# A change to a kernel

A Trainium2 kernel in Tile. Each change is traced through the code before it is run; then its result is given, and at the end why.

## The inputs

From the reference program:

~~~python
D_MODEL = 1024
BATCH = 1
SEQ = 256
DEPTH = 2
CTX_LEN = 256
GRID_W = 64
HEAD_DIM = 64
BRANCH_W = D_MODEL // 2
N_BRANCH = 4
NA_HEADS = BRANCH_W // HEAD_DIM
NA_WIN_H = 8
NA_WIN_W = 16
ROPE_THETA = 10000.0
ROPE_AXIS_DIM = HEAD_DIM // 2
ROPE_FREQS = ROPE_AXIS_DIM // 2
FNET_GROUPS = 4
FNET_GROUP_W = BRANCH_W // FNET_GROUPS
GMLP_CHUNK = 128
GMLP_GROUPS = 8
GMLP_GROUP_W = BRANCH_W // GMLP_GROUPS
HGRN_HEADS = 8
HGRN_DK = BRANCH_W // HGRN_HEADS
HGRN_DV = BRANCH_W // HGRN_HEADS
HGRN_CHUNK = 64
EPS = 1e-6
F_FLOOR = 1e-30
NEG_INF = -1e30
F32 = jnp.float32
IN_NAMES = ('a_q', 'a_k', 'a_v', 'a_g', 'b_x', 'b_g', 'c_u', 'c_v', 'c_g',
            'd_q', 'd_f_fwd', 'd_f_bwd', 'd_i', 'd_g', 'gate_0', 'gate_1', 'gate_2', 'gate_3')
IN_SIZES = (BRANCH_W,) * 14 + (D_MODEL,) * N_BRANCH
IN_W = 14 * BRANCH_W + N_BRANCH * D_MODEL
kernel_name = 'hybrid_gated_branch_flow_block'
_drawn_inputs = setup_inputs
def setup_inputs(seed: int = 0) -> dict:
    key = jax.random.key(seed)
    ks = jax.random.split(key, 18)
    def nrm(k, shape, scale):
        return jax.random.normal(k, shape, F32) * scale
    return {
        'x': nrm(ks[0], (BATCH, SEQ, D_MODEL), 1.0),
        'c': nrm(ks[1], (BATCH, D_MODEL), 1.0),
        'ctx': nrm(ks[2], (BATCH, CTX_LEN, D_MODEL), 1.0),
        'c_ctx': nrm(ks[3], (D_MODEL,), 1.0),
        'w_ada': nrm(ks[4], (DEPTH, D_MODEL, 3 * D_MODEL), D_MODEL ** -0.5),
        'b_ada': nrm(ks[5], (DEPTH, 3 * D_MODEL), 0.02),
        'g_pre': 1.0 + nrm(ks[6], (DEPTH, D_MODEL), 0.02),
        'g_post': 1.0 + nrm(ks[7], (DEPTH, D_MODEL), 0.02),
        'w_in': nrm(ks[8], (DEPTH, D_MODEL, IN_W), D_MODEL ** -0.5),
        'na_rpb': nrm(ks[9], (DEPTH, NA_HEADS, 2 * NA_WIN_H - 1, 2 * NA_WIN_W - 1), 0.5),
        'fnet_w': nrm(ks[10], (DEPTH, FNET_GROUPS, FNET_GROUP_W, FNET_GROUP_W), FNET_GROUP_W ** -0.5),
        'gmlp_norm_g': 1.0 + nrm(ks[11], (DEPTH, BRANCH_W), 0.02),
        'gmlp_ws': nrm(ks[12], (DEPTH, GMLP_GROUPS, GMLP_CHUNK, GMLP_CHUNK), GMLP_CHUNK ** -0.5),
        'gmlp_bs': 1.0 + nrm(ks[13], (DEPTH, GMLP_GROUPS, GMLP_CHUNK), 0.02),
        'hgrn_lb_logits': nrm(ks[14], (DEPTH, 2, BRANCH_W), 0.5),
        'hgrn_norm_g': 1.0 + nrm(ks[15], (DEPTH, BRANCH_W), 0.02),
        'w_branch': nrm(ks[16], (DEPTH, N_BRANCH, BRANCH_W, D_MODEL), BRANCH_W ** -0.5),
        'w_out': nrm(ks[17], (DEPTH, D_MODEL, D_MODEL), D_MODEL ** -0.5),
    }
def setup_inputs(seed=0):
    import zlib
    import numpy as np
    out = dict(_drawn_inputs(seed))
    spreads = {}
    factors = {'g_post': 3.794,
     'gmlp_norm_g': 22.497,
     'gmlp_bs': 22.401,
     'hgrn_norm_g': 29.742,
     'na_rpb': 8.0}
    for name, (base, spread) in spreads.items():
        noise = np.random.default_rng([zlib.crc32(name.encode()), seed]).standard_normal(out[name].shape)
        drawn = base * np.exp(spread * noise) if base else spread * noise
        out[name] = jnp.asarray(drawn.astype(out[name].dtype))
    for name, factor in factors.items():
        out[name] = (out[name] * factor).astype(out[name].dtype)
    return out
~~~

## The kernel

This version passes the check below. Parts that the changes do not touch are left out, as marked.

~~~python
import heapq
from contextlib import ExitStack
import numpy as np
import concourse.bass as bass
import concourse.tile as tile
from concourse import mybir
from concourse._compat import with_exitstack
F32 = mybir.dt.float32
F32R = mybir.dt.float32r
BF16 = mybir.dt.bfloat16
I32 = mybir.dt.int32
U8 = mybir.dt.uint8
AF = mybir.ActivationFunctionType
ALU = mybir.AluOpType
AX = mybir.AxisListType
D = 1024
NK = 8
EPS = 1e-6
NLEV = 6
NSLOT = 16
NFIRST = 5
AHEAD = 1
LATEM = 6
EARLYW = (6,)
NAMES = ['a_q', 'a_k', 'a_v', 'a_g', 'b_x', 'b_g', 'c_u', 'c_v', 'c_g', 'd_q', 'd_f_fwd', 'd_f_bwd', 'd_i', 'd_g']
TGROUPS = ['a_v', 'c_v', 'd_i']
MGROUPS = [n for n in NAMES if n not in TGROUPS]
def V(ap, off, dims):
    part = list(ap.ap)[0]
    return bass.AP(tensor=ap.tensor, offset=ap.offset + off, ap=[list(part)] + [list(d) for d in dims])
def bc(ap, n):
    dims = [list(d) for d in list(ap.ap)]
    return bass.AP(tensor=ap.tensor, offset=ap.offset, ap=dims + [[0, n]])
class Clock:
    PARTS = 256
    def __init__(self, nc):
        self.nc = nc
        self.pe = self.act = self.dve = self.pool = self.sp = self.dma = 0.0
        self.ready = 0.0
        self.mode, self.table = (128, 128), None
        self.written, self.read, self.rings, self.last, self.over = {}, {}, {}, {}, set()
        self.port = dict(dve=0.0, pool=0.0)
    def places(self, ap):
        if ap.tensor.name not in self.rings:
            return []
        (step, np_), *dims = [list(d) for d in ap.ap]
        first, free = divmod(ap.offset, step) if step else (0, ap.offset)
        low = free + sum(min(0, s * (n - 1)) for s, n in dims)
        high = free + sum(max(0, s * (n - 1)) for s, n in dims)
        g = self.rings[ap.tensor.name][1]
        return [(ap.tensor.name, h, i) for h in range(first // 64, (first + np_ - 1) // 64 + 1)
                for i in range(low // g, high // g + 1)]
    def tile(self, ring, bufs, name, psum):
        held = self.rings.setdefault(ring, [])
        free = 0.0
        if len(held) >= bufs:
            free = self.last.get(held.pop(self.first(held)), 0.0)
        held.append(name)
        self.rings[name] = (free, 512 if psum else self.PARTS)
    def first(self, held):
        over = [i for i, name in enumerate(held) if name in self.over]
        return min(over, key=lambda i: self.last.get(held[i], 0.0)) if over else 0
    def free(self, place):
        ring, bufs = place
        held = self.rings.get(ring, [])
        return self.last.get(held[self.first(held)], 0.0) if len(held) >= bufs else 0.0
    def when(self, ins, outs, own):
        t = 0.0
# ... lines 69 to 81 left out
    def done(self, ins, outs, own, t):
        for ap in ins:
            for k in self.places(ap):
                self.read.setdefault(k, {})[own] = t
                self.last[k[0]] = t
        for ap in outs:
            for k in self.places(ap):
                self.written[k] = t, own
                self.read.pop(k, None)
                self.last[k[0]] = t
    def product(self, out, lhsT, rhs, cost):
        mode = tuple(32 if n <= 32 else 64 if n <= 64 else 128 for n in (lhsT.shape[0], lhsT.free_size()))
        t = self.when([(lhsT, 0.1), (rhs, 0.0)], [out], "pe")
        if mode != self.mode:
            self.pe += 0.23 if mode == (128, 128) else 0.09
            self.mode = mode
        self.pe = max(self.pe, t) + cost / 1000
        self.done([lhsT, rhs], [out], "pe", self.pe + 0.16)
        self.ready = max(self.ready, self.pe + 0.16)
    def matmul(self, out, lhsT, rhs, **kw):
        self.nc.tensor.matmul(out, lhsT=lhsT, rhs=rhs, **kw)
        n, m = rhs.free_size(), lhsT.free_size()
        if lhsT.dtype == F32R:
            c = n / 2.4 + 13.5
        else:
            both = (4 if m <= 32 else 2 if m <= 64 else 1) * (2 if lhsT.shape[0] <= 64 else 1)
            c = 2 * max(2 * n / 2.4 / both, 110 if both == 1 else 20 if both == 4 and m > 32 else 30 if both == 2 else 10)
        self.product(out, lhsT, rhs, c)
    def transpose(self, out, in_, identity):
        self.nc.tensor.transpose(out, in_, identity)
        self.product(out, in_, identity, 110)
class Eng:
    OUT = ("out", "accum_out")
    def __init__(self, clock, eng, name):
        self._c, self._e, self._n = clock, eng, name
    def __getattr__(self, op):
        f = getattr(self._e, op)
        def call(*a, **k):
# ... lines 120 to 124 left out
            ins = [x for what, x in aps if what not in self.OUT] + (outs if op == "copy_predicated" else [])
            psum = any(x.tensor.name in c.rings and c.rings[x.tensor.name][1] == 512 for x in ins)
            out = outs[0]
            n = max(x.free_size() for x in ins + outs[:1])
# ... lines 129 to 135 left out
            if me == "act":
                t = 0.83 * n + 95 + (90 if "accum_out" in k else 0)
                func = k.get("func", a[2] if len(a) > 2 else None)
                if func in (AF.Sigmoid, AF.Exp) and func != c.table:
                    c.table, t = func, t + 1290
            elif me == "pool":
                t = (2.16 if op == "tensor_tensor" else 1.2) * n + 190
            else:
                fast = op in ("tensor_scalar", "tensor_copy") and not psum
                t = (0.53 if fast else 1.045) * n + 66 + (80 if "accum_out" in k else 0)
            start = max(getattr(c, me), c.when([(x, 0) for x in ins], outs, me))
            two = not psum and (len(ins) > 1 and ins[1].free_size() > 1 or me == "dve" and fast)
            if two and me in c.port and op != "copy_predicated":
                start = max(start, max(v for k, v in c.port.items() if k != me))
                c.port[me] = start + t / 1000
# ... lines 151 to 155 left out
class Tiles:
    def __init__(self, clock, pool, bufs, psum=False, known=True):
        self.c, self.p, self.bufs, self.psum, self.known = clock, pool, bufs, psum, known
    def tile(self, shape, dt, name, tag=None, bufs=None):
        t = self.p.tile(shape, dt, name=name, **({"tag": tag} if tag else {}), **({"bufs": bufs} if bufs else {}))
        own = t[tuple(slice(None) for _ in shape)].tensor.name
        self.c.tile((id(self), tag if self.known else own), bufs or self.bufs, own, self.psum)
        return t
class Order:
    LAG, NEAR, BUSY, RAWS = 0.1, 0.3, 0.6, 3
    def __init__(self, clock, dma, prepare):
        self.c, self.dma, self.prepare = clock, dma, prepare
        self.heap, self.n, self.open = [], 0, set()
        self.units, self.raw, self.ready = [], [], {}
        self.flight = {"w": 0, "v": 0, "s": 0, "a": 0}
        self.room = {"w": 4, "v": 1, "s": 1, "a": 3}
    def spawn(self, name, gen):
        self.open.add(name)
        heapq.heappush(self.heap, (self.c.ready + self.LAG, self.n, name, gen))
        self.n += 1
    def step(self):
# ... lines 177 to 179 left out
        try:
            next(gen)
        except StopIteration:
            self.open.discard(name)
# ... lines 184 to 188 left out
    def tick(self):
        self.load()
        while self.heap and self.heap[0][0] <= self.c.pe:
            self.step()
            self.load()
    def need(self, *names):
        for name in names:
            while any(o == name or o.startswith(name + ".") for o in self.open):
                self.step()
                self.load()
    def load(self, force=False):
        keep = self.c.ready
        while self.transfer(force) or any(self.advance(item, force) for item in self.raw):
            if force:
                break
        self.c.ready = keep
    def transfer(self, force):
        if not self.units or len(self.raw) >= self.RAWS:
            return False
        u = self.units[0]
        if not force and u["kind"] in "wv" and self.c.free(self.place) > self.c.pe + self.NEAR:
            return False
        self.units.pop(0)
        self.raw.append(dict(u=u, raw=self.dma(u), gen=None, ask=None))
        return True
    def advance(self, item, force):
# ... lines 215 to 223 left out
        eng, at = item["ask"]
        if not force and eng and (getattr(c, eng) > c.pe + self.BUSY or at() > max(c.pe, getattr(c, eng)) + self.NEAR):
            return False
        try:
            item["ask"] = next(item["gen"])
        except StopIteration as e:
            self.ready[u["key"]] = e.value
            self.raw.remove(item)
            self.c.over.add(item["raw"].tensor.name)
        return True
    def take(self, key):
        while key not in self.ready:
            n = len(self.raw) + len(self.units), [id(i["ask"]) for i in self.raw]
            self.load(True)
            assert n != (len(self.raw) + len(self.units), [id(i["ask"]) for i in self.raw]), key
        return self.ready.pop(key)
    def release(self, kind="w"):
        self.flight[kind] -= 1
    def run(self, tasks):
        for t in tasks:
            self.c.ready = self.c.pe
            for what in t:
                if what is not None:
                    self.need(*what)
                self.c.ready = self.c.pe
                self.tick()
        while self.heap:
            self.step()
@with_exitstack
def block(ctx: ExitStack, tc: tile.TileContext, a: dict, out: bass.AP):
    nc = tc.nc
    ck = Clock(nc)
    def pool(name, bufs, known=True, **kw):
        return Tiles(ck, ctx.enter_context(tc.tile_pool(name=name, bufs=bufs, **kw)), bufs, "space" in kw, known)
    cst = pool("cst", 1, False)
    res = pool("res", 1, False)
    wp = pool("wp", 4)
    slot = pool("slot", NSLOT, False)
# ... lines 262 to 265 left out
    PS = bass.MemoryType.PSUM
    pp = pool("pp", 3, space=PS)
    psm = pool("psm", 3, space=PS)
    phg = pool("phg", 1, space=PS)
    mm, transpose = ck.matmul, ck.transpose
    act, dve, gps = Eng(ck, nc.scalar, "act"), Eng(ck, nc.vector, "dve"), Eng(ck, nc.gpsimd, "pool")
    sync = Eng(ck, nc.sync, "sp")
    def ps_big(name):
        return pp.tile([128, 512], F32, name=name, tag="pp")
    def ps_sm(name):
        return psm.tile([128, 512], F32, name=name, tag="sm")
    def ps_hg(name):
        return phg.tile([128, 2, 512], F32, name=name, tag="hg")
    def big(shape, name, dt=F32):
        return slot.tile(shape, dt, name=name, tag="slot")
    def bigs(n, width, name, dt=F32, tags=None):
        per = n // len(tags) if tags else 1024 // width
        tiles = {}
        def at(i):
            if i // per not in tiles:
                shape, key = [128, min(per, n), width], f"{name}_{i // per}"
                tiles[i // per] = hg.tile(shape, dt, name=key, tag=tags[i // per]) if tags else big(shape, key, dt)
            return tiles[i // per][:, i % per, :]
        return at
    def const(key, shape, dt=F32):
        t = cst.tile(shape, dt, name="c_" + key)
        sync.dma_start(t, a[key])
        return t
    def rsqrt(v, shape, name):
        seed = sml.tile(shape, I32, name=name + "_i", tag="nwi")
        dve.tensor_scalar(out=seed, in0=v.bitcast(I32), scalar1=1, scalar2=None, op0=ALU.logical_shift_right)
        dve.tensor_scalar(out=seed, in0=seed, scalar1=-1.0, scalar2=float(0x5F3759DF), op0=ALU.mult, op1=ALU.add)
        y = sml.tile(shape, F32, name=name + "_y", tag="nwy")
        t = sml.tile(shape, F32, name=name + "_t", tag="nwt")
        src = seed.bitcast(F32)
        for i in range(3):
            if i:
                dve.scalar_tensor_tensor(out=t, in0=v, scalar=0.25 ** i, in1=src, op0=ALU.mult, op1=ALU.mult)
            else:
                dve.tensor_tensor(out=t, in0=src, in1=v, op=ALU.mult)
            dve.tensor_tensor(out=t, in0=t, in1=src, op=ALU.mult)
            dve.scalar_tensor_tensor(out=y, in0=t, scalar=-3.0, in1=src, op0=ALU.add, op1=ALU.mult)
            src = y
        return y
    def split(hi, lo, x, eng=None):
        act.activation(hi, x, AF.Copy)
        (eng or dve).tensor_tensor(out=lo, in0=x, in1=hi.bitcast(F32), op=ALU.subtract)
    cBox = []
    def dma(u):
        n = u["src"].free_size() * u["src"].shape[0] // 128
        if u["kind"] == "a":
            raw = big([128, n], u["key"])
        else:
            raw = wp.tile([128, n], F32, name=u["key"], tag="raw", bufs=3)
        sync.dma_start(raw, u["src"])
        return raw
    def prepare(u, raw):
        landed = lambda: ck.when([(raw, 0)], [], None)
        if u["kind"] == "v":
            for s in u["streams"]:
                yield "dve", landed
                junk = t2k.tile([128, 1024], BF16, name=u["key"] + "j", tag="t2k")
# ... lines 328 to 334 left out
        if u["kind"] == "s":
            nth = [key for key, _ in first].index(u["key"])
            if nth == NFIRST - 1:
                hl = hg.tile([128, 2, n], F32R, name=u["key"] + "hl", tag="Q")
                hi, lo = hl[:, 0, :], hl[:, 1, :]
            elif nth == NFIRST - 2:
                hi, lo = (hg.tile([128, n], F32R, name=u["key"] + x, tag=tag) for x, tag in (("h", "Sd"), ("l", "gs")))
            else:
                hi, lo = big([128, n], u["key"] + "h", F32R), big([128, n], u["key"] + "l", F32R)
        else:
            hi = wp.tile([128, n], F32R, name=u["key"] + "h", tag="whi", bufs=4)
            lo = wp.tile([128, n], F32R, name=u["key"] + "l", tag="wlo", bufs=4)
        yield "act", lambda: ck.when([(raw, 0)], [hi], "act")
        act.activation(hi, raw, AF.Copy)
        yield "dve", lambda: ck.when([(raw, 0), (hi, 0)], [lo], "dve")
        dve.tensor_tensor(out=lo, in0=raw, in1=hi.bitcast(F32), op=ALU.subtract)
        return hi, lo
    od = Order(ck, dma, prepare)
    od.place = (id(wp), "raw"), 3
    def unit(key, src, kind="w", **kw):
        od.units.append(dict(key=key, src=src.rearrange("p k c -> p (k c)"), kind=kind, **kw))
        return key
    hhi = res.tile([128, NK, 512], F32R, name="hhi")
    hlo = res.tile([128, NK, 512], F32R, name="hlo")
    def proj(ps, w, cols):
        hi, lo = w
        for k in range(NK):
            s = slice(k * 128, k * 128 + 128)
            mm(ps, lhsT=hi[:, s], rhs=hlo[:, k, cols], start=k == 0, stop=False)
            mm(ps, lhsT=lo[:, s], rhs=hhi[:, k, cols], start=False, stop=False)
            mm(ps, lhsT=hi[:, s], rhs=hhi[:, k, cols], start=False, stop=k == NK - 1)
            if k < NK - 1:
                yield
    scA = cst.tile([128, 2, 8], F32, name="scA")
    shB = cst.tile([128, 2, 8], F32, name="shB")
    def set_mod(l, sh, sc):
        for s in range(2):
            dve.tensor_tensor(out=shB[:, s, :], in0=sh[:, :, s], in1=bada[:, l, 0:8], op=ALU.add)
            dve.tensor_tensor(out=scA[:, s, :], in0=sc[:, :, s], in1=bada[:, l, 8:16], op=ALU.add)
            dve.scalar_tensor_tensor(out=scA[:, s, :], in0=scA[:, s, :], scalar=1.0, in1=gpre[:, l, :],
                                     op0=ALU.add, op1=ALU.mult)
    def cond_rows():
        cB = bigs(2, D, "cB")
        for s in range(2):
            sync.dma_start(cB(s), a["crow"][:, s, :].to_broadcast([128, D]))
            sg = big([128, D], "cBs")
            act.activation(sg, cB(s), AF.Sigmoid)
            dve.tensor_tensor(out=cB(s), in0=cB(s), in1=sg, op=ALU.mult)
        return cB
    def sum_rows(acc, name):
        ps = ps_sm(name + "ss")
        for t in range(acc.free_size() // 128):
            for j in range(0, 128, 32):
                mm(ps[j:j + 32, t:t + 1], lhsT=acc[:, t * 128 + j:t * 128 + j + 32], rhs=ones, start=True, stop=True)
        return ps
    def rms_rows(ps, nt, name):
        v = sml.tile([128, nt], F32, name=name + "v", tag="ss")
        dve.tensor_scalar(out=v, in0=ps[:, 0:nt], scalar1=1.0 / D, scalar2=EPS, op0=ALU.mult, op1=ALU.add)
        r = rsqrt(v, [128, nt], name)
        yield
        R = ps_sm(name + "R")[:, 0:nt * 128]
        for t in range(nt):
            mm(R[:, t * 128:t * 128 + 128], lhsT=r[:, t:t + 1].to_broadcast([128, 128]), rhs=eye8, start=True, stop=True)
        return R
    def residual(s, x, O, acc, name):
        over4 = lambda R: V(R, 0, [[0, 4], [1, 256]])
        R = yield from rms_rows(sum_rows(acc, name + "o"), 2, name + "o")
        for q in range(2):
            dve.tensor_tensor(out=O[q], in0=O[q], in1=over4(R), op=ALU.mult)
            dve.tensor_tensor(out=x[q], in0=x[q], in1=O[q], op=ALU.add)
            act.activation(O[q], x[q], AF.Square)
        dve.tensor_tensor(out=O[0], in0=O[0], in1=O[1], op=ALU.add)
        for n in (2, 1):
            dve.tensor_tensor(out=O[0][:, 0:n, :], in0=O[0][:, 0:n, :], in1=O[0][:, n:2 * n, :], op=ALU.add)
        yield
        R = yield from rms_rows(sum_rows(O[0][:, 0, :], name + "x"), 2, name + "x")
        for q in range(2):
            y = O[q]
            dve.tensor_tensor(out=y, in0=x[q], in1=over4(R), op=ALU.mult)
            for jj in range(4):
                scale_shift(4 * q + jj, s, y[:, jj, :])
    def scale_shift(k, s, y):
        cols = slice(s * 256, s * 256 + 256)
        act.activation(y, y, AF.Identity, scale=scA[:, s, k:k + 1], bias=shB[:, s, k:k + 1])
        split(hhi[:, k, cols], hlo[:, k, cols], y)
    cT = const("cT", [128, NK, 2])
    xF = [hg.tile([128, 4, 512], F32, name=f"xT{q}", tag=tag) for q, tag in enumerate("FK")]
    xT = [xF[q // 2][:, q % 2 * 2:q % 2 * 2 + 2, :] for q in range(4)]
    for q in range(4):
        sync.dma_start(xT[q], a["xT"][:, 2 * q:2 * q + 2].rearrange("p k s t -> p k (s t)"))
    eye = const("eye", [128, 128])
    bada = const("bada", [128, 2, 24])
    gpre = const("gpre", [128, 2, 8])
    sel = const("sel", [128, 2])
    bada1 = cst.tile([128, 8], F32, name="bada1")
    eye8 = cst.tile([128, 128], F32, name="eye8")
    gps.tensor_scalar(out=eye8, in0=eye, scalar1=-0.125, scalar2=None, op0=ALU.mult)
    ones = cst.tile([128, 1], F32, name="ones")
    gps.memset(ones, 1.0)
    def start(first, rest):
        cs = cst.tile([128, NK, 32], F32, name="cs")
        gps.memset(cs, 0.0)
        csig = cst.tile([128, NK, 2], F32, name="csig")
        act.activation(csig, cT, AF.Sigmoid)
        dve.tensor_tensor(out=cs[:, :, 0:2], in0=csig, in1=cT, op=ALU.mult)
        dve.tensor_scalar(out=bada1, in0=bada[:, 0, 8:16], scalar1=1.0, scalar2=None, op0=ALU.add)
        acc = big([128, 2, 512], "xacc")
        act.activation(acc, xT[0], AF.Square)
        for q in range(1, 4):
            sq = big([128, 2, 512], f"xq{q}")
            act.activation(sq, xT[q], AF.Square)
            dve.tensor_tensor(out=acc, in0=acc, in1=sq, op=ALU.add)
        dve.tensor_tensor(out=acc[:, 0, :], in0=acc[:, 0, :], in1=acc[:, 1, :], op=ALU.add)
        od.load()
        ss = sum_rows(acc[:, 0, :], "x0")
        def ada(j):
            ps = ps_sm(f"ada{j}")[:, 0:256]
            for half in range(2):
                w = od.take(f"wa{j}{half}")
                for k in range(4):
                    mm(ps[32 * k:32 * k + 32, :], lhsT=cs[:, 4 * half + k, :], rhs=w[:, k * 256:k * 256 + 256],
                       start=half == 0, stop=half == 1, skip_group_check=True)
                od.release("a")
                od.load()
            rows = t2k.tile([128, 256], F32, name=f"adarows{j}", tag="t1k", bufs=3)
            act.activation(rows, ps, AF.Copy)
            return rows
        rows = [ada(j) for j in range(AHEAD)]
        R = yield from rms_rows(ss, 4, "x0")
        places = [ps_big, ps_big, ps_big, ps_sm, ps_sm]
        gens = []
        def more(upto):
            for g in gens:
                while g[1] < upto:
                    next(g[0], None)
                    g[1] += 1
        for j in range(NK):
            dve.tensor_tensor(out=xT[j // 2][:, j % 2, :], in0=xT[j // 2][:, j % 2, :], in1=R, op=ALU.mult)
            if j + AHEAD < NK:
                rows.append(ada(j + AHEAD))
            tps = ps_hg(f"adaT{j}")[:, 0, :]
            for i in range(2):
                mm(tps[:, 2 * i:2 * i + 2], lhsT=rows[j][:, i * 128:i * 128 + 128], rhs=sel, start=True, stop=True)
            dve.tensor_scalar(out=shB[:, :, j], in0=tps[:, 0:2], scalar1=bada[:, 0, j:j + 1], scalar2=None, op0=ALU.add)
            dve.tensor_scalar(out=scA[:, :, j], in0=tps[:, 2:4], scalar1=bada1[:, j:j + 1], scalar2=gpre[:, 0, j:j + 1],
                              op0=ALU.add, op1=ALU.mult)
            for s in range(2):
                scale_shift(j, s, xT[j // 2][:, j % 2, s * 256:s * 256 + 256])
            if 1 <= j <= len(first):
                key, _ = first[j - 1]
                w = od.take(key)
                ps = places[j - 1]("first" + key)
                gens.append([proj(ps, w, slice(0, 512)), 0, ps])
            more(j)
        rest()
        for (gen, _, ps), (_, done) in zip(gens, first):
# ... lines 491 to 493 left out
    masks = cst.tile([128, NLEV, 64], U8, name="masks")
    biast = cst.tile([128, 5, 256], F32, name="biast")
    gps.memset(biast[:, 4, :], 0.0)
    lb1 = cst.tile([128, 8], F32, name="lb1")
    om1 = cst.tile([128, 8], F32, name="om1")
    gts = [cst.tile([128, 8, 2], F32, name=f"gt{l}") for l in range(2)]
    mod1 = cst.tile([128, 16, 2], F32, name="mod1")
    swap = [i ^ 16 for i in range(32)]
    def lower_bounds(lbl):
        lbt = sml.tile([128, 8], F32, name="lbt", bufs=1)
        lmx = sml.tile([128, 8], F32, name="lmx", bufs=1)
        le = sml.tile([128, 2, 8], F32, name="le", bufs=1)
        dve.tensor_tensor(out=lmx, in0=lbl[:, 0, :], in1=lbl[:, 1, :], op=ALU.max)
        for i in range(2):
            dve.tensor_tensor(out=le[:, i, :], in0=lbl[:, i, :], in1=lmx, op=ALU.subtract)
        act.activation(le, le, AF.Exp)
        dve.tensor_tensor(out=lbt, in0=le[:, 0, :], in1=le[:, 1, :], op=ALU.add)
# ... lines 511 to 513 left out
        dve.tensor_tensor(out=lb1, in0=le[:, 0, :], in1=le[:, 1, :], op=ALU.add)
        dve.tensor_tensor(out=lb1, in0=lb1, in1=le[:, 0, :], op=ALU.subtract)
        dve.tensor_scalar(out=lb1, in0=lb1, scalar1=0.0, scalar2=None, op0=ALU.max)
        dve.tensor_scalar(out=om1, in0=lb1, scalar1=-1.0, scalar2=1.0, op0=ALU.mult, op1=ALU.add)
    def layer(l, stream, first):
# ... lines 519 to 521 left out
        ns = nw // 2
        allc = slice(0, nQ)
        tasks = []
        hp = [slice(0, 64), slice(64, 128)]
        def munit(name, m):
            return unit(f"w{l}{name}{m}", a["win"][l, MGROUPS.index(name) * 4 + m])
        def task(f):
            tasks.append(f())
        def sig(ps, name):
            sg = t2k.tile([128, ps.free_size()], F32, name=name + "sg", tag="sg", bufs=2)
            act.activation(sg, ps, AF.Sigmoid)
            return sg
        def simple(key, name, done, cols=allc):
            if L0 and len(first) < NFIRST:
                od.units[-1]["kind"] = "s"
                first.append((key, done))
                return
            def f():
                w = od.take(key)
                ps = ps_big(name)[:, 0:cols.stop - cols.start]
                yield from proj(ps, w, cols)
                od.release()
                done(ps)
            task(f)
        hst = [{} for _ in range(2)]
        I = bigs(4, 512, f"I{l}")
        yDf = bigs(4, nQ, f"yD{l}")
        QT = ns * 512
        I_open = [True]
        def gate_done(m, d):
            def done(ps):
                st, j = hst[m // 2], m % 2
                if "F" not in st:
                    st["F"] = hg.tile([128, 2, 2, 2, 256], F32, name=f"F{l}{m}", tag="F")
                    st["K"] = hg.tile([128, 2, 2, 2, 256], F32, name=f"K{l}{m}", tag="K")
                F, K = st["F"][:, 1 - d, :, j, :], st["K"][:, d, :, j, :]
                ps = ps.rearrange("p (s t) -> p s t", s=2)
                act.activation(F, ps, AF.Sigmoid)
                act.activation(K, ps, AF.Sigmoid, scale=-1.0)
                if not L0:
                    c = slice(d * 4 + m, d * 4 + m + 1)
                    dve.tensor_scalar(out=F, in0=F, scalar1=om1[:, c], scalar2=lb1[:, c], op0=ALU.mult, op1=ALU.add)
                    dve.tensor_scalar(out=K, in0=K, scalar1=om1[:, c], scalar2=None, op0=ALU.mult)
                dve.tensor_scalar(out=F, in0=F, scalar1=1e-30, scalar2=None, op0=ALU.max)
            return done
        def query_done(m):
            def done(ps):
                st = hst[m // 2]
                if "Q" not in st:
                    st["Q"] = hg.tile([128, 2, ns, 2, 256], F32, name=f"Q{l}{m}", tag="Q")
                act.activation(st["Q"][:, 0, :, m % 2, :], ps.rearrange("p (s t) -> p s t", s=ns), AF.Copy)
                if m % 2:
                    K, Q = st["K"], st["Q"]
                    dve.tensor_tensor(out=V(Q, QT, [[1, QT]]), in0=V(K, 0, [[1, QT]]), in1=V(K, 1024, [[1, QT]]), op=ALU.add)
            return done
        def dgate_done(m):
            def done(ps):
                st = hst[m // 2]
                sg = sig(ps, f"dg{l}{m}")
                if "gs" not in st:
                    st["gs"] = hg.tile([128, 2, nQ], F32, name=f"gs{l}{m}", tag="gs")
                dve.scalar_tensor_tensor(out=st["gs"][:, m % 2, :], in0=ps, scalar=hng[:, l, m:m + 1], in1=sg,
                                         op0=ALU.mult, op1=ALU.mult)
                if m % 2:
                    od.spawn(f"D{l}.{m // 2}", hgrn(m // 2, **st))
            return done
        def hgrn_proj(g):
            for m in (2 * g, 2 * g + 1):
                for d, name in enumerate(('d_f_fwd', 'd_f_bwd')):
                    simple(munit(name, m), f"z{name}{l}{m}", gate_done(m, d), slice(0, 512))
            for m in (2 * g, 2 * g + 1):
                simple(munit('d_q', m), f"q{l}{m}", query_done(m))
            for m in (2 * g, 2 * g + 1):
                simple(munit('d_g', m), f"dg{l}{m}", dgate_done(m))
        def toks(name, dst, tts):
            keys = [unit(f"w{l}{name}{u}", a["wtk"][l, TGROUPS.index(name), u]) for u in range(4)]
            def f():
                pss = []
                for u, key in enumerate(keys):
                    hi, lo = od.take(key)
                    for n, tt in enumerate(tts):
                        if u == 0:
                            pss.append((ps_sm if n == 3 else ps_big)(f"{name}{l}{tt}"))
                        c = slice(tt * 128, tt * 128 + 128)
                        for k in range(2 * u, 2 * u + 2):
                            s = slice(k % 2 * 512, k % 2 * 512 + 512)
                            mm(pss[n], lhsT=hlo[:, k, c], rhs=hi[:, s], start=k == 0, stop=False)
                            mm(pss[n], lhsT=hhi[:, k, c], rhs=lo[:, s], start=False, stop=False)
                            mm(pss[n], lhsT=hhi[:, k, c], rhs=hi[:, s], start=False, stop=k == NK - 1)
                            yield
                        if u == 3:
# ... lines 613 to 616 left out
        def head_sums(ps, x, n):
            for w in range(n):
                for j in range(0, 128, 32):
                    mm(ps[j:j + 32, 2 * w:2 * w + 2], lhsT=x[:, w * 128 + j:w * 128 + j + 32], rhs=hsel, start=True, stop=True)
        def hgrn(g, F, K, Q, gs):
            n_ = f"h{l}{g}"
            nW = QT // 128
            Sd = hg.tile([128, 2, nW, 64], F32, name=n_ + "Sd", tag="Sd")
            def products(name, keys, queries):
                ps = ps_hg(n_ + name)
                for W in range(nW):
                    for p in range(2):
                        for i in range(2):
                            mm(ps[hp[p], i, W * 64:W * 64 + 64], lhsT=keys(hp[i], W, p), rhs=queries(hp[i], W, p),
                               start=True, stop=True)
                return ps[:, :, 0:nW * 64].rearrange("p i (w t) -> p i w t", t=64)
            flat = lambda x, d, c: V(x, d * QT + c, [[1, 64]])
# ... lines 634 to 637 left out
            S = V(F, 0, [[nW * 128, 2], [128, nW], [1, 128]])
            tot, NB, h = F, 1024, 1
            turns = lambda step, n: [d for d in ([2 * h, n // (2 * h)], [step + h, 2], [1, h]) if d[1] > 1]
            for lev in range(NLEV + 1):
                ki = big([128, QT], n_ + f"ki{lev}")
                act.activation(V(ki, 0, [[2 * h, QT // (2 * h)], [h, 2], [1, h]]), V(K, 0, turns(1024, QT)), AF.Copy)
                yield
# ... lines 645 to 658 left out
                nt = (hs.tile([128, 2, NB // 2], F32, name=n_ + f"t{lev}", tag=f"tot{lev}") if lev > 1
                      else t2k.tile([128, 2, NB // 2], F32, name=n_ + "t1", tag="t2k") if lev
# ... lines 661 to 690 left out
            st = t2k.tile([128, 2, 2, 2, 64], F32, name=n_ + "st", tag="t2k")
# ... lines 692 to 722 left out
            v = sml.tile([128, nw * 4], F32, name=n_ + "v", tag="v8")
# ... lines 724 to 734 left out
        def new_y(name):
            return bigs(4, nQ, f"yh{name}{l}", F32R), bigs(4, nQ, f"yl{name}{l}", F32R)
        def rope(src, dst, name):
            sh = t2k.tile([128, 256], F32, name=name + "sh", tag="t1k", bufs=3)
            dve.stream_shuffle(sh, src, swap)
            dve.tensor_tensor(out=sh, in0=sh, in1=sinT, op=ALU.mult)
            dve.tensor_tensor(out=dst, in0=src, in1=cosT, op=ALU.mult)
            dve.tensor_tensor(out=dst, in0=dst, in1=sh, op=ALU.add)
        def attention(m, qkt, Vt, ag, y2):
# ... lines 744 to 751 left out
            for qt in range(2):
# ... lines 753 to 758 left out
                for i in range(2):
                    n_, n = f"a{l}{m}{i}{qt}", 2 * qt + i
                    P = t2k.tile([128, 512], F32, name=n_ + "P", tag="P", bufs=4)
                    mx = sml.tile([128, 1], F32, name=n_ + "mx", tag="mx")
# ... lines 763 to 765 left out
                    nm = sml.tile([128, 1], F32, name=n_ + "nm", tag="nm")
# ... lines 767 to 769 left out
            for P, nm in Pq:
                sm = sml.tile([128, 1], F32, name=f"a{l}{m}sm", tag="smx")
# ... lines 772 to 785 left out
            if L0:
# ... lines 787 to 794 left out
                for ps in pss:
                    nm = sml.tile([128, 2], F32, name=f"a{l}{m}cnm", tag="cnm")
                    sm = sml.tile([128, 2], F32, name=f"a{l}{m}csm", tag="csm")
                    dve.tensor_reduce(out=nm, in_=ps.rearrange("p (a b) -> p a b", a=2), axis=AX.X, op=ALU.max, negate=True)
                    P = t2k.tile([128, 512], F32, name=f"a{l}{m}cP", tag="P", bufs=4)
# ... lines 800 to 832 left out
            y = t2k.tile([128, nQ], F32, name=f"ya{l}{m}", tag="t2k")
            dve.tensor_tensor(out=y, in0=ops, in1=ag, op=ALU.mult)
            split(y2[0](m), y2[1](m), y)
        def attention_gates():
            sa = bigs(4, nQ, f"sa{l}")
            for m in range(4):
                def done(ps, m=m):
                    sg = sig(ps, f"ag{l}{m}")
                    dve.tensor_tensor(out=sa(m), in0=ps, in1=sg, op=ALU.mult)
                simple(munit('a_g', m), f"ag{l}{m}", done)
            y2 = new_y('A')
            return y2, lambda: attention_tasks(sa, y2)
        def attention_tasks(sa, y2):
            Vt = bigs(4, 512, f"V{l}")
            toks('a_v', Vt, range(4))
            for m in range(4):
                kq, kk = munit('a_q', m), munit('a_k', m)
                def f(m=m, kq=kq, kk=kk):
                    yield (f"A{l}.{m - 2}",)
                    QK = big([128, 1024], f"QK{l}{m}")
                    q, k = QK[:, 0:nQ], QK[:, 512:1024]
                    QR = t2k.tile([128, 512], F32, name=f"QR{l}{m}", tag="QR", bufs=2)
# ... lines 855 to 870 left out
        def fourier_weights(ab):
            for q in range(2):
                aps = ps_sm(f"f{l}{q}ab")
                for g in range(2):
                    for i in range(2):
                        c = g * 256 + i * 128
                        mm(aps[:, c:c + 128], lhsT=dftc[:, i * 128:i * 128 + 128], rhs=wf[:, 2 * q + g, :], start=True, stop=True)
                act.activation(ab[:, 2 * q:2 * q + 2, :].rearrange("p a b -> p (a b)"), aps, AF.Copy)
            if L0:
                sync.dma_start(wf, a["wf"][1])
            yield
        def fourier(q, ab, z, sg, y2):
# ... lines 883 to 908 left out
            for b in range(n // 2):
# ... lines 910 to 914 left out
                y = t2k.tile([128, 512], F32, name=n_ + "y", tag="t2k")
# ... lines 916 to 921 left out
        def silu_held(ps, name):
            sg = sig(ps, name)
            sh = t2k.tile([128, nQ], F32, name=name + "sh", tag="sh", bufs=2)
            dve.tensor_tensor(out=sh, in0=ps, in1=sg, op=ALU.mult)
            return sh
        ab = []
        def fourier_begin():
            ab.append(big([128, 4, 256], f"f{l}AB"))
            od.spawn(f"B{l}.w", fourier_weights(ab[0]))
# ... lines 931 to 936 left out
                    def f(q=q, g=g, kx=kx, box=box):
                        w = od.take(kx)
                        ps = ps_big(f"bx{l}{q}{g}")[:, 0:nQ]
                        yield from proj(ps, w, allc)
                        od.release()
                        if g == 0:
                            box["z"] = big([128, 2, nQ], f"z{l}{q}")
                        act.activation(box["z"][:, g, :], ps, AF.Copy)
# ... lines 945 to 947 left out
                    def f(q=q, g=g, kg=kg, box=box):
                        w = od.take(kg)
                        ps = ps_big(f"bg{l}{q}{g}")[:, 0:nQ]
                        yield from proj(ps, w, allc)
                        od.release()
                        if g == 0:
                            box["sh"] = big([128, 2, nQ], f"sb{l}{q}")
                        sg = sig(ps, f"bg{l}{q}{g}")
                        dve.tensor_tensor(out=box["sh"][:, g, :], in0=ps, in1=sg, op=ALU.mult)
                        if g:
                            od.spawn(f"B{l}.{q}", fourier(q, ab[0], box["z"], box["sh"], y2))
                    task(f)
            return y2
        def gmlp_tasks():
            vn = bigs(nw, 512, f"vn{l}")
            toks('c_v', vn, range(nw))
            def mix():
# ... lines 965 to 967 left out
                ss = sml.tile([128, nw], F32, name=f"vss{l}", tag="vss")
                for t in range(nw):
                    sq = t2k.tile([128, 512], F32, name=f"vsq{l}", tag="t2k")
# ... lines 971 to 989 left out
            for m in range(4):
                kg, ku = munit('c_g', m), munit('c_u', m)
                def f(m=m, kg=kg, ku=ku):
# ... lines 993 to 1003 left out
                    y = t2k.tile([128, nQ], F32, name=n_ + "y", tag="t2k")
# ... lines 1005 to 1012 left out
        G = sml.tile([128, 2, 8], F32, name=f"gg{l}", tag="gg", bufs=2)
        def merge(r, y2, need, fill=(), turn=1, ms=range(8), cols=allc):
            fill, pair = list(fill), [None]
            n = cols.stop - cols.start
# ... lines 1017 to 1071 left out
        def merge_tokens(r, y2, need, turn=1):
            for u in range(2):
# ... lines 1074 to 1097 left out
                task(f)
        def turned(u):
            for j in (4 * u, 4 * u + 2):
                ps = ps_sm(f"mt{j}")
                for k in range(2):
                    for tt in range(2):
                        transpose(ps[:, k * 256 + tt * 128:k * 256 + tt * 128 + 128],
                                  mT(tt)[:, (j + k) * 128:(j + k) * 128 + 128], eye)
                split(V(mh(j), 0, [[1, 512]]), V(ml(j), 0, [[1, 512]]), ps)
            yield
        def across(ps_of, src_of, dst, rhs):
            for u in range(2):
                ps = ps_sm(ps_of + str(u))
                for j in range(4):
                    if rhs is None:
                        transpose(ps[:, j * 128:j * 128 + 128], src_of(4 * u + j), eye)
                    else:
                        mm(ps[:, j * 128:j * 128 + 128], lhsT=src_of(4 * u + j), rhs=rhs, start=True, stop=True)
                act.activation(dst[:, u * 512:u * 512 + 512], ps, AF.Copy)
        xt = None if L0 else bigs(2, 1024, "xt")
        Gr = None if L0 else bigs(1, 1024, "Gr")
        def residual_rows(x):
            for tt in range(2):
                across(f"xt{tt}", lambda j: x[j // 4][:, j % 4, tt * 128:tt * 128 + 128], xt(tt), None)
                yield
        def gate_rows():
            across("Gr", lambda j: G[:, 0, j:j + 1].to_broadcast([128, 128]), Gr(0), eye8)
            yield
        def finish_tokens():
            keys = [[unit(f"wo{l}{u}{q}", a["wot"][u, q]) for q in range(4)] for u in range(2)]
            def f():
                O = bigs(2, 1024, "Ot")
                ss = sml.tile([128, 2, 2], F32, name="oss", tag="oss", bufs=1)
                yield ("M.0", "Gr")
                for u in range(2):
                    pss = []
                    for q in range(4):
                        if u == 0 and q == 2:
                            yield ("M.1",)
                        for tt in token_product(pss, keys[u][q], q, 3, (mh, ml), f"o{u}"):
                            if tt is not None:
                                c = slice(u * 512, u * 512 + 512)
                                sq = t2k.tile([128, 512], F32, name=f"osq{u}{tt}", tag="t2k")
# ... lines 1141 to 1143 left out
                for tt in range(2):
                    v = sml.tile([128, 1], F32, name=f"ov{tt}", tag="ov")
# ... lines 1146 to 1154 left out
        def finish(s):
            keys = [unit(f"wo{l}{s}{j}", a["wout"][l, j]) for j in range(8)]
            def f():
# ... lines 1158 to 1160 left out
                O = [big([128, 4, 256], f"O{l}{s}{q}") for q in range(2)]
                acc = t2k.tile([128, 256], F32, name=f"oacc{l}{s}", tag="oacc", bufs=2)
                c = slice(s * 256, s * 256 + 256)
                for j in range(8):
# ... lines 1165 to 1174 left out
                    sq = acc if j == 0 else t2k.tile([128, 256], F32, name=f"osq{l}", tag="t1k", bufs=3)
# ... lines 1176 to 1183 left out
        def then(f):
            def g():
                f()
                yield
            task(g)
        def wait(*names):
            def g():
                yield names
            task(g)
        def gates():
            for s in range(ns):
                dve.tensor_tensor(out=G[:, s, :], in0=gts[l][:, :, s], in1=bada[:, l, 16:24], op=ALU.add)
                dve.tensor_tensor(out=G[:, s, :], in0=G[:, s, :], in1=gpost[:, l, :], op=ALU.mult)
# ... lines 1197 to 1251 left out
    T = layer(0, stream, first)
# ... lines 1253 to 1264 left out
    def rest():
        m32 = big([128, NLEV, 64], "m32", I32)
        sync.dma_start(m32, a["masks"])
        dve.tensor_copy(masks, m32)
        for t, key in late_consts:
            sync.dma_start(t, a[key])
        sync.dma_start(wf, a["wf"][0])
        lower_bounds(lbl)
    def later(key, shape):
        t = cst.tile(shape, F32, name="c_" + key)
        late_consts.append((t, key))
        return t
# ... lines 1277 to 1286 left out
    wf = cst.tile([128, 4, 128], F32, name="wf")
# ... lines 1288 to 1323 left out
    ada = g["w_ada"]
# ... lines 1325 to 1331 left out
    cols = np.concatenate([np.arange(512) + 512 * NAMES.index(n) for n in MGROUPS] + [np.arange(7168, 11264)])
    o["win"] = c(win[:, :, cols].reshape(2, 8, 128, 76, 128).transpose(0, 3, 2, 1, 4))
    cols = np.concatenate([np.arange(512) + 512 * NAMES.index(n) for n in TGROUPS])
# ... lines 1335 to 1346 left out
    bias = np.where(valid, g["na_rpb"][:, :, ri, ci], f(-1e30))
# ... lines 1348 to 1356 left out
def kernel(**inputs):
# ... lines 1358 to 1361 left out
    for name, v in _layout(inputs).items():
        arrays["in_" + name] = v
        args[name] = nc.dram_tensor("in_" + name, v.shape, mybir.dt.from_np(v.dtype), kind="ExternalInput").ap()
    out = nc.dram_tensor("out", (2, 128, 1024), F32, kind="ExternalOutput").ap()
# ... lines 1366 to 1370 left out
~~~

## The check

Each version is built for the chip and then run in the instruction-level simulator with its race detector on. The run must end, and the outputs must be finite and agree with the reference within bounds. A version can fail by a data race, a semaphore race, a deadlock, NaN or inf, wrong values, a read of memory that it has not written, or a refusal by the build. The simulator fills memory that was never written with NaN and refuses most reads of bytes that still belong to an earlier tile. Tile gives a tile its slot at its first write; tiles of one tag take their slots in the order in which the code first writes them, while other ready work may be reordered; a deadlock over slots is found when the kernel is built.

## Change 1, to the kernel above

~~~diff
--- before.py
+++ after.py
@@ -19,7 +19,6 @@
 NLEV = 6
 NSLOT = 16
 NFIRST = 5
-AHEAD = 1
 LATEM = 6
 EARLYW = (6,)
 NAMES = ['a_q', 'a_k', 'a_v', 'a_g', 'b_x', 'b_g', 'c_u', 'c_v', 'c_g', 'd_q', 'd_f_fwd', 'd_f_bwd', 'd_i', 'd_g']
@@ -408,15 +407,14 @@
             dve.tensor_tensor(out=O[0][:, 0:n, :], in0=O[0][:, 0:n, :], in1=O[0][:, n:2 * n, :], op=ALU.add)
         yield
         R = yield from rms_rows(sum_rows(O[0][:, 0, :], name + "x"), 2, name + "x")
-        for q in range(2):
-            y = O[q]
-            dve.tensor_tensor(out=y, in0=x[q], in1=over4(R), op=ALU.mult)
-            for jj in range(4):
-                scale_shift(4 * q + jj, s, y[:, jj, :])
-    def scale_shift(k, s, y):
-        cols = slice(s * 256, s * 256 + 256)
-        act.activation(y, y, AF.Identity, scale=scA[:, s, k:k + 1], bias=shB[:, s, k:k + 1])
-        split(hhi[:, k, cols], hlo[:, k, cols], y)
+        for k in range(NK):
+            conditioned(k, s, x[k // 4][:, k % 4, :], R, O[k // 4][:, k % 4, :])
+    def conditioned(k, s, x, R, y):
+        hi, lo = (h[:, k, s * 256:s * 256 + 256] for h in (hhi, hlo))
+        shift = shB[:, s, k:k + 1]
+        dve.scalar_tensor_tensor(out=y, in0=x, scalar=scA[:, s, k:k + 1], in1=R, op0=ALU.mult, op1=ALU.mult)
+        act.activation(hi, y, AF.Identity, bias=shift)
+        dve.scalar_tensor_tensor(out=lo, in0=y, scalar=shift, in1=hi.bitcast(F32), op0=ALU.add, op1=ALU.subtract)
     cT = const("cT", [128, NK, 2])
     xF = [hg.tile([128, 4, 512], F32, name=f"xT{q}", tag=tag) for q, tag in enumerate("FK")]
     xT = [xF[q // 2][:, q % 2 * 2:q % 2 * 2 + 2, :] for q in range(4)]
@@ -438,15 +436,16 @@
         act.activation(csig, cT, AF.Sigmoid)
         dve.tensor_tensor(out=cs[:, :, 0:2], in0=csig, in1=cT, op=ALU.mult)
         dve.tensor_scalar(out=bada1, in0=bada[:, 0, 8:16], scalar1=1.0, scalar2=None, op0=ALU.add)
-        acc = big([128, 2, 512], "xacc")
-        act.activation(acc, xT[0], AF.Square)
-        for q in range(1, 4):
+        ss = ps_sm("x0ss")
+        for q in range(4):
             sq = big([128, 2, 512], f"xq{q}")
             act.activation(sq, xT[q], AF.Square)
-            dve.tensor_tensor(out=acc, in0=acc, in1=sq, op=ALU.add)
-        dve.tensor_tensor(out=acc[:, 0, :], in0=acc[:, 0, :], in1=acc[:, 1, :], op=ALU.add)
+            for k in range(2):
+                for t in range(4):
+                    for j in range(0, 128, 32):
+                        mm(ss[j:j + 32, t:t + 1], lhsT=sq[:, k, t * 128 + j:t * 128 + j + 32], rhs=ones,
+                           start=q + k + t == 0, stop=q == 3 and k == 1, skip_group_check=True)
         od.load()
-        ss = sum_rows(acc[:, 0, :], "x0")
         def ada(j):
             ps = ps_sm(f"ada{j}")[:, 0:256]
             for half in range(2):
@@ -459,8 +458,18 @@
             rows = t2k.tile([128, 256], F32, name=f"adarows{j}", tag="t1k", bufs=3)
             act.activation(rows, ps, AF.Copy)
             return rows
-        rows = [ada(j) for j in range(AHEAD)]
-        R = yield from rms_rows(ss, 4, "x0")
+        def turned(j):
+            tps = ps_hg(f"adaT{j}")[:, 0, :]
+            for i in range(2):
+                mm(tps[:, 2 * i:2 * i + 2], lhsT=rows[j][:, i * 128:i * 128 + 128], rhs=sel, start=True, stop=True)
+            dve.tensor_scalar(out=shB[:, :, j], in0=tps[:, 0:2], scalar1=bada[:, 0, j:j + 1], scalar2=None, op0=ALU.add)
+            dve.tensor_scalar(out=scA[:, :, j], in0=tps[:, 2:4], scalar1=bada1[:, j:j + 1], scalar2=gpre[:, 0, j:j + 1],
+                              op0=ALU.add, op1=ALU.mult)
+        roots = rms_rows(ss, 4, "x0")
+        next(roots)
+        rows = [ada(0)]
+        turned(0)
+        R = yield from roots
         places = [ps_big, ps_big, ps_big, ps_sm, ps_sm]
         gens = []
         def more(upto):
@@ -469,17 +478,14 @@
                     next(g[0], None)
                     g[1] += 1
         for j in range(NK):
-            dve.tensor_tensor(out=xT[j // 2][:, j % 2, :], in0=xT[j // 2][:, j % 2, :], in1=R, op=ALU.mult)
-            if j + AHEAD < NK:
-                rows.append(ada(j + AHEAD))
-            tps = ps_hg(f"adaT{j}")[:, 0, :]
-            for i in range(2):
-                mm(tps[:, 2 * i:2 * i + 2], lhsT=rows[j][:, i * 128:i * 128 + 128], rhs=sel, start=True, stop=True)
-            dve.tensor_scalar(out=shB[:, :, j], in0=tps[:, 0:2], scalar1=bada[:, 0, j:j + 1], scalar2=None, op0=ALU.add)
-            dve.tensor_scalar(out=scA[:, :, j], in0=tps[:, 2:4], scalar1=bada1[:, j:j + 1], scalar2=gpre[:, 0, j:j + 1],
-                              op0=ALU.add, op1=ALU.mult)
+            if j:
+                turned(j)
             for s in range(2):
-                scale_shift(j, s, xT[j // 2][:, j % 2, s * 256:s * 256 + 256])
+                c = slice(s * 256, s * 256 + 256)
+                x = xT[j // 2][:, j % 2, c]
+                conditioned(j, s, x, R[:, c], x)
+            if j + 1 < NK:
+                rows.append(ada(j + 1))
             if 1 <= j <= len(first):
                 key, _ = first[j - 1]
                 w = od.take(key)
~~~

### Trace

1. Hunks in order.
 - Constant `AHEAD` is removed.
 - `residual` tail: the `over4(R)` multiply plus `scale_shift` becomes eight `conditioned(k, s, ...)` calls. These touch `O`, `x`, `R` (PSUM, tag "sm"), `scA`, `shB`, `hhi` and `hlo`.
 - `scale_shift` is replaced by `conditioned`: one DVE product with `scA` and `R`, one ScalarE write of `hi`, one DVE write of `lo`.
 - `start`, sums: `xacc` and its adds go. Four `xq{q}` slot tiles feed one-column matmuls accumulating into `ss`, a "sm" tile.
 - `start`, middle: `turned(j)` is factored out, using `phg`. `rms_rows` is stepped by `next(roots)`, then `ada(0)`, `turned(0)`, `yield from roots`.
 - `start`, loop: the separate `xT *= R` is gone. The order in a trip is now `turned(j)`, `conditioned(j, 0/1)`, `ada(j + 1)`, then the `first` projections.

2. `AHEAD`: its printed uses were `range(AHEAD)` and `j + AHEAD` in `start`, and both are deleted. `rows = [ada(0)]` and `ada(j + 1)` stand in their place, so no name is left undefined in the printed lines.

3. Are the operands of `conditioned` legal and equal in value?
 - `y = (x * scA) * R`; one tensor is in SBUF, one in PSUM, and the scalar is a [128,1] SBUF column. The Trainium skill allows VectorE one PSUM tensor input, so this is legal.
 - Then `hi = round(y + shift)` and `lo = (y + shift) - hi`. The old code had x·R·scA + shift, so this is the same function up to rounding.
 - In `residual`, `R` is 256 wide (`nt` = 2), and `x[k // 4][:, k % 4, :]` is taken as the matching 256 columns. `O[0][:, 0, :]` is read by `sum_rows` before `conditioned(0, ...)` overwrites it, and Tile orders that write after the read.
 - In `start`, `R[:, c]` has c = 0:256 or 256:512 of a 512-wide `R`, and `x` is updated in place element for element. The values close.

4. Do the sums over `ss` accumulate properly? The flag is `start=q + k + t == 0`.
 - First trip, q=0, k=0, t=0: j = 0, 32, 64, 96 each issue with start, output `ss[j:j+32, 0:1]`. M is 32, so each clears the bits of the bank in its own quadrant only.
 - t=1, 2, 3 at q=0, k=0: no start; bits at columns 1 to 3 are clear, so each overwrites and sets its bit. No start is issued in that quadrant afterwards.
 - Middle trip, q=1, k=1, t=2: the bit is set and the product adds.
 - Last, q=3, k=1, t=3: stop. Each column gets 4 × 2 = 8 products, one per k tile of the 1024 rows. Row j+p of column t is token t·128 + j + p, the old layout. PE order keeps the starts ahead of the rest. This closes at the start flag's t term.

5. Does stepping `rms_rows` by hand break the generator? `next(roots)` runs `v` and `rsqrt` and stops at the bare `yield`. `yield from roots` resumes after it and receives `R` as the return value. `start` still contains `yield from`, so it stays a generator, though that line no longer yields outward. `ss` is read once, into `v`, so its slot can be freed.

6. Is `scA` written before it is used? `turned(j)` reads `rows[j]`. At j=0, `rows` holds `ada(0)` and `turned(0)` has run. At j=1, `ada(1)` was appended in trip 0. At j=7, `ada(7)` was appended in trip 6. The indices hold.

7. Now the slots of tag "sm": `psm = pool("psm", 3, space=PS)`. First writers in code order are `x0ss`, `ada0`, `x0R`, `ada1` through `ada5`, `places[3]`, `ada6`, `places[4]`, `ada7`. The list is `places = [ps_big, ps_big, ps_big, ps_sm, ps_sm]`. `first` fills while `len(first) < NFIRST`, NFIRST = 5, so trips 1 to 5 each take one place.
 - Trip 0: `x0ss` is done and `ada0` is copied to `rows`, so `x0R` plus one rotating `ada` fit.
 - Trip 4: `ada(5)`, then `places[3]` takes a "sm" tile. `more(4)` issues its products for k = 0 to 3, so its first write is in this trip. Live: `x0R`, first[3], and one slot shared by the `ada` tiles.
 - Trip 5: `ada(6)` uses the third slot and is released by `act.activation(rows, ps, AF.Copy)`. Then `places[4]` takes that slot and `more(5)` writes it with k = 0 to 4.
 - Trip 6: `ada(7)` needs a slot. All three belong to `x0R`, first[3] and first[4].

8. Which of the three can be released without `ada(7)`?
 - first[3] and first[4]: each proj has k = 7 still to do, reading `hhi[:, 7]` and `hlo[:, 7]`. These are written by `conditioned(7, s, ...)`. Their evacuation comes after `rest()`, in the loop over `zip(gens, first)` (body left out), and cannot precede the final product that stops the group.
 - `x0R`: its last readers are `conditioned(7, 0, ...)` and `conditioned(7, 1, ...)`, in `dve.scalar_tensor_tensor(out=y, in0=x, scalar=scA[:, s, k:k + 1], in1=R, ...)`.
 - That instruction reads `scA[:, s, 7]`, written by `turned(7)`, which reads `tps`, made from `rows[7]`, which is copied out of the PSUM tile of `ada(7)`.
 So `ada(7)` waits for a slot whose every holder waits for `ada(7)`.

9. Did the earlier form meet the same wall, with 3 slots and the same places? There the tile of `ada(7)` also came after `places[4]`. But the last read of `R` was `dve.tensor_tensor(out=xT[j // 2]..., in0=xT..., in1=R, op=ALU.mult)` at j=7, which used neither `scA` nor `rows`. That instruction was ready on its own and could be scheduled ahead, releasing `R` for `ada(7)`. Fusing `scA` into the read of `R` removes exactly that independence.

10. Can reordering escape? First writes of one tag follow code order, so `ada7` cannot get its slot before first[3] and first[4] have theirs. `x0R` precedes them all. Nothing else in "sm" could be released, since `ada6` is already gone and its slot is held by first[4]. `psm` has no per-tile `bufs` override in `ps_sm`. The cycle holds on any schedule.

11. Remaining places, briefly. `phg` has one buffer and `turned(j)` holds it only until its two DVE reads, so it turns freely. Slot tiles in `start` number four (`xq0` to `xq3`), as before (`xacc`, `xq1` to `xq3`). The `od.load` in `ada` and the left-out `step` and `advance` add no "sm" tile in the printed lines.

12. Weighing: the arithmetic, accumulation flags and operands close. The one fault is the circular wait over the three "sm" slots at `ada(7)`, which depends on no timing. The forecast is that building the schedule finds a deadlock before anything is simulated.

Verdict before the run: it deadlocks (chance of passing: 4 in 100).

### Result

The version deadlocked.

~~~text
DeadlockException: Deadlock detected!
Tile ada7_600 (needed by I-601, InstMatmult from kernel.py::101) is waiting for a slot of tag 'sm' of pool 'psm' (bufs=3); all of that tag's slots are held by firstw0d_f_bwd1_507, firstw0d_q0_561, x0R_328.
Tile q01_717 (needed by I-718, InstMatmult from kernel.py::101) is waiting for a slot of tag 'pp' of pool 'pp' (bufs=3); all of that tag's slots are held by firstw0d_f_bwd0_422, firstw0d_f_fwd0_387, firstw0d_f_fwd1_464.
Tile w0a_g1h_764 (needed by I-766, InstActivation from kernel.py::119) is waiting for a slot of tag 'whi' of pool 'wp' (bufs=4); all of that tag's slots are held by w0a_g0h_727, w0d_g0h_551, w0d_g1h_607, w0d_q1h_498.
Tile w0d_i0_780 (needed by I-781, InstDMACopy from kernel.py::119) is waiting for a slot of tag 'raw' of pool 'wp' (bufs=3); all of that tag's slots are held by w0a_g1_732, w0a_g2_737, w0a_g3_762.
If the tiles on a line above must be live at the same time, raise bufs= for their tag or give some of them another tag.
  line 1372, in kernel: with tile.TileContext(nc) as tc:
~~~

## Trying a fix

Steps 7 and 8 found this: `ada7_600` is `ada(7)`, and the three holders of `sm` are `x0R_328`, `firstw0d_f_bwd1_507` (`places[3]`) and `firstw0d_q0_561` (`places[4]`). A repair must let `x0R` go without `scA`; an SBUF copy of `R` does.

~~~diff
--- before.py
+++ after.py
@@ -470,5 +470,7 @@
         rows = [ada(0)]
         turned(0)
-        R = yield from roots
+        Rp = yield from roots
+        R = big([128, 512], "x0Rs")
+        act.activation(R, Rp, AF.Copy)
         places = [ps_big, ps_big, ps_big, ps_sm, ps_sm]
         gens = []
~~~

The only reader of `x0R` is now the copy, which needs nothing from `ada(7)`, so that tile's slot comes free and the fused product stays. The new tile takes one of 16 slots until `conditioned(7, 1, ...)`. Beside it stand six weight halves and the `wa` tiles, each freed by its own products, so room should suffice. The left-out loading code and later layers, which the deadlock kept from running, remain the risk. Chance of passing: 86 in 100.

The patched version passed the check.

The run confirms that with `R` copied to SBUF the build finds no deadlock and the outputs agree; the patched version was not run on a chip. It cures the fault: `x0R` can go before `ada(7)` needs a place. The fused product stays. The price is one ScalarE copy, which the first `conditioned` waits for, and one of the 16 slots. Issuing `ada(7)` before `places[4]` is another place to mend, untested. So the word "must" in the try is too strict: that order would let `ada(7)` use the slot before `places[4]` takes it, with `x0R` still held.

## Why change 1 failed

The deciding rule: a tile needs a free slot of its tag, as the message shows, and a slot comes free only after the last access to its holder.

Before the change the last reader of `R` was `in1=R, op=ALU.mult` on `xT`, which used no `scA`; the scheduler could run it ahead and free `R`. The copy restores that independence without splitting the fused product. The message's other lines (pp, whi, raw) name later tiles, likely blocked behind the same stall.

On a chip. The build stops while the instructions are being ordered, so no program exists and nothing reaches a chip.

The trace in hindsight. Steps 7, 8 and 10 decided it and hold. The body of the loop that evacuates the first products is left out; step 8 rested on its position after `rest()` and on the unfinished k = 7 product, and the message agrees. The deadlock says nothing of the values in steps 3 and 4, since the failing version was never simulated; the patched version keeps those lines, though in `start` it reads `R` from SBUF, and passed.

To carry over. When an edit makes the last use of a tile depend on a later tile of the same tag, list every holder of that tag's slots at the later tile's first write and check that one of them can be released without the later tile.
